# A change to a kernel

A Trainium2 kernel in raw Bass. Each change is traced through the code before it is run; then its result is given, and at the end why.

## The inputs

From the reference program:

~~~python
D_MODEL = 1024
BATCH = 1
SEQ = 256
DEPTH = 1
D_MIX = D_MODEL
ATTN_HEAD_DIM = 64
ATTN_HEADS = (D_MIX // 2) // ATTN_HEAD_DIM
ATTN_WIDTH = ATTN_HEADS * ATTN_HEAD_DIM
DILATED_PATTERNS = ((128, 1), (512, 4), (2048, 16))
ALIBI_MAX_BIAS = 8.0
HGRN_KEY_DIM = 128
HGRN_VAL_DIM = 128
HGRN_HEADS = (D_MIX - ATTN_WIDTH) // HGRN_VAL_DIM
HGRN_WIDTH = HGRN_HEADS * HGRN_VAL_DIM
HGRN_FDIM = HGRN_HEADS * HGRN_KEY_DIM
HGRN_CHUNK = 64
IN_SPLITS = (ATTN_WIDTH, ATTN_WIDTH, ATTN_WIDTH, HGRN_FDIM, HGRN_FDIM, HGRN_FDIM, HGRN_WIDTH, HGRN_WIDTH)
D_IN = 3 * ATTN_WIDTH + 3 * HGRN_FDIM + 2 * HGRN_WIDTH
N_EXPERTS = 16
CAPACITY_FACTOR = 2
D_FF_EXPERT = D_MODEL
NORM_EPS = 1e-6
NEG_INF = -1e30
HEAD_DIM = 64
D_RWKV = D_MODEL // 2
RWKV_HEADS = D_RWKV // HEAD_DIM
DECAY_LORA = 64
ICL_LORA = 64
GATE_LORA = 128
RWKV_GN_EPS = 64e-5
D_MOBA = D_MODEL // 2
MOBA_HEADS = D_MOBA // HEAD_DIM
MOBA_BLOCK = 256
MOBA_TOPK = 3
MOBA_Q_CHUNK = 32
D_SSM = D_MODEL // 2
def setup_inputs(seed=0):
    out = dict(first_inputs(seed))
    for name, value in second_inputs(seed + 1).items():
        if name != "x":
            out[name + "_2"] = value
    return out
def setup_inputs(seed=0):
    import zlib
    import numpy as np
    out = dict(_drawn_inputs(seed))
    spreads = {}
    factors = {'attn_q_norm_w': 5.498,
     'attn_k_norm_w': 5.786,
     'hgrn_lb_fwd': 4.572,
     'hgrn_lb_bwd': 6.532,
     'hgrn_out_norm_w': 3.288,
     'norm2_w': 2.838,
     'rwkv_w2_2': 5.016,
     'rwkv_a0_2': 8.0,
     'rwkv_k_k_2': 37.032,
     'rwkv_k_a_2': 5.346,
     'rwkv_ln_w_2': 34.56,
     'rwkv_ln_b_2': 64.0,
     'ssm_a_re_2': 200.0,
     'ssm_glu_b_2': 58.331,
     'gate_b_2': 4.498,
     'router_group_b_2': 19.154,
     'router_expert_b_2': 17.732,
     'ln2_b_2': 2.735,
     'ssm_a_im_2': 53.736,
     'ssm_b_re_2': 57.872,
     'ssm_b_im_2': 64.0,
     'ssm_c_re_2': 64.0,
     'ssm_c_im_2': 64.0,
     'ssm_log_dt_2': 46.176}
    for name, (base, spread) in spreads.items():
        noise = np.random.default_rng([zlib.crc32(name.encode()), seed]).standard_normal(out[name].shape)
        drawn = base * np.exp(spread * noise) if base else spread * noise
        out[name] = jnp.asarray(drawn.astype(out[name].dtype))
    for name, factor in factors.items():
        out[name] = (out[name] * factor).astype(out[name].dtype)
    return out
~~~

## The kernel

This version passes the check below. Parts that the changes do not touch are left out, as marked.

~~~python
from contextlib import ExitStack
import numpy as np
import concourse.bass as bass
from concourse import mybir
F32 = mybir.dt.float32
ALU = mybir.AluOpType
ACT = mybir.ActivationFunctionType
AXX = mybir.AxisListType.X
P = 128
SEQ = 256
NT = SEQ // P
DM = 1024
KD = DM // P
HEADS, HD = 8, 64
# ... lines 15 to 17 left out
E2, FF2 = 32, 256
NG, EPG = 4, 8
# ... lines 20 to 23 left out
SLOTS, UNIT = 6, 4096
STAYS = P + CAP
RMS_EPS, LN_EPS, GN_EPS = 1e-6, 1e-5, 64e-5
DEEPNORM_ALPHA = 2 ** 0.25
LOW = 5
# ... lines 29 to 34 stand in the diff
        a = np.asarray(a, np.float32).reshape(P, -1)
        at[name] = (sum(x.shape[1] for x in parts), a.shape[1])
# ... lines 37 to 61 left out
    put("upper", np.stack([((r >> m + 1) == (c >> m + 1)) & ((c >> m) % 2 == 1) & ((r >> m) % 2 == 0)
                           for m in range(6)], 1))
# ... lines 64 to 70 stand in the diff
    return np.ascontiguousarray(np.concatenate(parts, 1)), at
COLUMN_VECTORS = [("norm1_w", 8), ("norm2_w", 8), ("norm2_w_by_four", 8), ("q_w", 1), ("k_w", 1), ("lb", 16), ("mu_lora", 2),
# ... lines 73 to 77 left out
SHARED = {
# ... lines 79 to 104 left out
    "m2_turned": ("pg_product", 4), "m2_down": ("rw_lora_out", 3), "m2_combined": ("rw_cum", 1),
    "l1_mean": ("b2_T", 2), "l1_var": ("pu_out0", 1), "l1_out": ("ssm_bT", 1), "x2_T": ("ssm_rotated", 8),
# ... lines 107 to 112 stand in the diff
    "m2_picks": ("r2_picks", 1), "m2_gathered": ("r2_gathered", 4), "r2_group": ("ssm_gelu_sigmoid", 1), "r2_exp": ("pm_out0", 10), "r2_tokens": ("pg_out1", 2),
    "m2_tokens": ("glu_sigmoid", 1), "m2_sigmoid": ("rw_lora_act", 1), "m2_turned_out": ("rw_gate", 1),
    "m2_y1": ("rw_post", 2), "l2_ss": ("rw_sd", 1), "l2_sd": ("rw_exp", 4),
}
class Stage:
    def __init__(self, tensor=None, vector=None, scalar=None, gpsimd=None, sync=None, done=None, held=(),
                 mag=None, v=None, y=None, parts=None):
        self.parts = parts
        self.tensor, self.vector, self.scalar, self.gpsimd, self.sync = tensor, vector, scalar, gpsimd, sync
        self.done, self.held, self.mag, self.v, self.y = done, held, mag, v, y
# ... lines 123 to 128 left out
    return Stage(tensor=whole(tensor), vector=whole(vector), scalar=whole(scalar),
                 parts=(tensor, vector, scalar), **other)
# ... lines 131 to 169 left out
    return bass.AP(tensor=ap.tensor, offset=ap.offset, ap=dims)
def two_blocks(nc, D, const_at, stop=99):
# ... lines 172 to 174 left out
    def inc(name):
        while name in shared:
            name = shared[name][0]
        if name not in sems:
            sems[name] = ctx.enter_context(nc.semaphore(name))
        return sems[name]
    def count(name, n):
        base, first = 0, name
        while name in shared:
            base += shared[name][1]
            name = shared[name][0]
        return inc(first), n + base
    with ctx:
        TOTAL = 52800
        arena = ctx.enter_context(nc.sbuf_tensor("arena", [P, TOTAL], F32))
        psum = ctx.enter_context(nc.psum_tensor("psum", [P, 8, 512], F32))
# ... lines 191 to 212 left out
        row_at, a = {}, 0
# ... lines 214 to 218 left out
            return bass.AP(tensor=D["rows"].tensor, offset=a, ap=[[0, P], [1, b - a]])
# ... lines 220 to 224 left out
        def tiny(n):
            small_used[0] += n
            assert small_used[0] <= 1140, small_used
            return small[:, small_used[0] - n:small_used[0]]
        ident = const("ident")
        places2 = ctx.enter_context(nc.sbuf_tensor("places2", [1, TRIPLES + 2], mybir.dt.int32))
        x_sb = cols.take("x", NT * DM).rearrange("p (t d) -> p t d", t=NT)
        def bank(b, n=512):
            return psum[:, b, 0:n]
# ... lines 234 to 431 left out
        def attention_by_pairs(tag, src, inputs_done, out, mask, norm, qkT=None, banks_free=(), out_banks=(7, 7), second_free=(),
                               score_rows=None):
# ... lines 434 to 475 left out
            def gpsimd(pool):
                pool.wait_ge(*count("p1_out0", 4))
                for t in range(NT):
                    pool.tensor_tensor(sq.rearrange("p (t c) -> p t c", t=NT)[:, t], qk[:, t], qk[:, t], ALU.mult)\
                        .then_inc(inc(tag + "_squares"), 1)
# ... lines 481 to 504 left out
                def turn(h):
                    pe.wait_ge(*count(tag + "_probs", h + 1))
                    if norm and h >= 1:
                        pe.wait_ge(*count(tag + "_probsT", h))
                    if not norm and h >= 2:
                        pe.wait_ge(*count(tag + "_probsT", h - 1))
                    for t in range(NT):
                        for k in range(keys[t] // P):
                            o = k * SEQ + t * P - rows_from[k]
                            mm = pe.transpose(bank(turned_banks[h % 2])[:, o:o + P],
                                              sc[h % 4][:, t, k * P:(k + 1) * P], ident)
                    mm.then_inc(inc(tag + "_probs_turned"), 1)
# ... lines 517 to 581 left out
                def take_out(p):
                    dve.wait_ge(*count(tag + "_weighed", p + 1))
                    dve.tensor_copy(out[:, p], weighed(p)).then_inc(inc(tag + "_out"), 1)
# ... lines 585 to 818 left out
                dve.sem_inc(inc("hg_low"), 1)
                yield
                dve.tensor_reduce(near, low.rearrange("p (l e) -> p e l", l=LOW), AXX, ALU.add).then_inc(inc("hg_near"), 1)
# ... lines 822 to 919 left out
        hid = cols.take("e1_hid", 512)[:, 0:256]
# ... lines 921 to 930 left out
        FIRST = 4
# ... lines 932 to 972 left out
                def turn(t, half):
                    pe.wait_ge(*count("o1_out0", 2 * t + half + 1))
                    for j in range(4):
                        mm = pe.transpose(turned[2 * t + half][:, j * P:(j + 1) * P],
                                          x_sb[:, t, (4 * half + j) * P:(4 * half + j + 1) * P], ident)
                    mm.then_inc(inc("n2_turned"), 1)
# ... lines 979 to 1156 left out
            def gpsimd(pool):
                o, i = (a.rearrange("p (a h c) -> p a h c", h=2, c=2 * CAP) for a in (crossed, chosen))
                w = aff.rearrange("p t e -> p (t e)").rearrange("p (a h e) -> p a h e", h=2, e=2)
                pool.wait_ge(*count("r_chosen", 2))
                pool.wait_ge(*count("r_gathered", 2 + KD))
                for h in range(2):
                    for e in range(2):
                        c = slice(CAP * e, CAP * e + CAP)
                        last = pool.tensor_tensor(o[:, :, 1 - h, c], i[:, :, h, c], along(w[:, :, h, e], CAP, 2), ALU.mult)
                last.then_inc(inc("r_gated_crossed"), 1)
# ... lines 1167 to 1403 left out
        def ssm_tables():
# ... lines 1405 to 1410 left out
            def gpsimd(pool):
# ... lines 1412 to 1416 left out
                mul = lambda o, a, b: step(pool.tensor_tensor(o, a, b, ALU.mult))
# ... lines 1418 to 1631 left out
            def gpsimd(pool):
                for s in range(HB):
                    c, sn = flat_cos[:, 512 * s:512 * s + 512], flat_sin[:, 512 * s:512 * s + 512]
                    x, pr = xs[s % 2], prs[s % 2]
                    pool.wait_ge(*count("ssm_scanned", s + 1))
                    if s >= 2:
                        pool.wait_ge(*count("ssm_emitted", s // 2))
                    pool.tensor_tensor(pr[:, 0], x[:, 0], c, ALU.mult)
                    pool.tensor_tensor(pr[:, 1], x[:, 1], sn, ALU.mult)
                    pool.tensor_tensor(pr[:, 2], x[:, 0], sn, ALU.mult)
                    pool.tensor_tensor(pr[:, 3], x[:, 1], c, ALU.mult).then_inc(inc("ssm_products"), 1)
# ... lines 1643 to 1670 left out
        gates = half_ring[:, 6144:12288].rearrange("p (c s) -> p c s", c=3 * KD)
# ... lines 1672 to 1684 left out
        def rwkv():
# ... lines 1686 to 1710 left out
            L = take("L", 1024).rearrange("p (t g s) -> p t g s", t=NT, g=HEADS)
# ... lines 1712 to 1787 left out
            def tensor(pe):
# ... lines 1789 to 1841 left out
                def each(b0, lhs, rhs, sem, turned_in, turned_out):
                    for n, e, c2 in blocks:
                        R = rows_of((c2 + e * turned_in) % 2)
# ... lines 1845 to 1847 left out
                for m in range(1, 6):
                    if m == 1:
                        pe.wait_ge(*count("rw_inv", 1))
                        for n, c2 in [(n, c2) for n in range(HEADS) for c2 in range(2)]:
                            R = rows_of(c2)
# ... lines 1853 to 2150 left out
        assert [cols.log[f"w2_slot{s}"][0] for s in (4, 5)] == list(W2_AT[4:])
        ln_rows = {n: cols.take(n, DM) for n in ("ln1_w", "ln1_b")}
# ... lines 2153 to 2159 stand in the diff
        def load_last_ln_rows(sp):
            for n in ("ln2_w", "ln2_b"):
                sp.dma_start(ln_rows[n], row_source(n, n)).then_inc(inc("ln2_rows_loaded"), 16)
        def load_first_ln_rows(act):
            act.wait_ge(*count("o2_product", 4))
            for n in ("ln1_w", "ln1_b"):
                act.dma_start(ln_rows[n], row_source(n, n)).then_inc(inc("ln1_rows_loaded"), 16)
        def out_and_norm():
            ones = late_a.take("o2_ones", P)
# ... lines 2169 to 2171 left out
            mean_var = [tiny(2) for t in range(NT)]
            ms, sd, rs, shift, unread = tiny(NT), tiny(NT), tiny(NT), tiny(NT), tiny(1)
            raw = [bank(4, 36), bank(0, 36)]
            turned = [bank(5), bank(6), bank(7), bank(5)]
            def tensor(pe):
# ... lines 2177 to 2187 left out
                def turn(t, half):
                    pe.wait_ge(*count("o2_out0", 2 * t + half + 1))
                    if (t, half) == (1, 1):
                        pe.wait_ge(*count("x2_T", 2))
                    for j in range(4):
                        dst = bank(6) if (t, half, j // 2) == (1, 1, 1) else turned[2 * t + half]
                        mm = pe.transpose(dst[:, j * P:(j + 1) * P],
                                          x_sb[:, t, (4 * half + j) * P:(4 * half + j + 1) * P], ident)
                        if j == 3 or (t, half, j) == (1, 1, 1):
                            mm.then_inc(inc("x2_turned"), 1)
# ... lines 2198 to 2245 left out
            def vector(dve):
# ... lines 2247 to 2258 left out
                def variance(t):
                    step(dve.bn_aggr(mean_var[t], parts[t]))
                    dve.tensor_scalar(ms[:, t:t + 1], mean_var[t][:, 1:2], LN_EPS, None, ALU.add).then_inc(inc("l1_var"), 1)
# ... lines 2262 to 2270 left out
                def rows():
# ... lines 2272 to 2311 left out
        def take_tokens(act, out, k, src):
            return act.activation(out[:, k], src, ACT.Identity, scale=late["ln1_w_by_eight"][:, k:k + 1],
                                  bias=late["ln1_b_by_eight"][:, k:k + 1])
        def route2():
# ... lines 2316 to 2318 left out
            ones, upto = arena[:, a0:a0 + P], late_const("rank_upto")
# ... lines 2320 to 2351 left out
            def scalar(act):
                out_norm2.v(act)
                act.wait_ge(*count("r2_gmax", 1))
                for t in range(NT):
                    ins = act.activation(eg[:, t], lg[:, t, 0:NG], ACT.Exp, bias=gmax[:, t:t + 1], accum_out=gsum[:, t:t + 1])
                ins.then_inc(inc("r2_group"), 1)
                act.wait_ge(*count("r2_emax", 1))
                for t in range(NT):
                    ins = act.activation(weight2[:, t], em[:, t], ACT.Exp, bias=emax[:, t:t + 1])
# ... lines 2361 to 2424 left out
            def rows(dve):
# ... lines 2426 to 2429 left out
                for t in range(NT):
                    by_eight = lambda a: a.rearrange("p (q k) -> p k q", k=KD)
                    last = dve.tensor_tensor(by_eight(x_sb[:, t]), x3n[:, t].rearrange("p (k q) -> p k q", k=KD),
                                             by_eight(ln_rows["ln1_w"]), ALU.mult)
# ... lines 2434 to 2451 stand in the diff
                act.activation(self.unread, ident[:, 0:1], ACT.Sqrt)
# ... lines 2453 to 2470 stand in the diff
            PAIRS, SUBS = E2 // 2, SEQ // ROOM
            R = 2 * SUBS
# ... lines 2473 to 2478 stand in the diff
            hid = [hid2[:, FF2 * j:FF2 * (j + 1)] for j in range(2)]
            a0 = late_a.log["o2_w"][0]
            picked = [arena[:, a0 + NT * P * j:a0 + NT * P * (j + 1)] for j in range(2)]
            a0 = cols.log["ln1_w"][0]
            turned = [arena[:, a0 + 512 * j:a0 + 512 * (j + 1)] for j in range(2)]
            a0 = cols.log["ln1_b"][0]
            y_sb = arena[:, a0:a0 + DM]
            in_ps, turned_ps, y_ps = bank(4), bank(5), banks(6, 2)
            x_words = x_sb.rearrange("p t d -> p (t d)")
            pair_tokens = x_words[:, 0:KD * P].rearrange("p (k c) -> p k c", k=KD)
            pair_chosen, pair_picked = (x_words[:, KD * P + NT * P * j:KD * P + NT * P * (j + 1)] for j in range(2))
# ... lines 2490 to 2505 stand in the diff
                sp.dma_start(lone_down, src.rearrange("(p k) n -> p (k n)", p=P)).then_inc(inc("m2_lone_loaded"), 16)
            def load_early(sp):
# ... lines 2508 to 2518 left out
            def experts_of(u):
                return range(3 * u, min(3 * u + 3, E2))
# ... lines 2521 to 2525 left out
                    unit(eng, PAIRS // 2 - 1, u, u == R - 1)
            def of_unit(g, u):
# ... lines 2528 to 2563 stand in the diff
                            sp.wait_ge(*count("m2_in", g * R + (q - 1) * SUBS))
                            for h in range(2):
                                load_in(sp, 2 * q + h, g * 4 + 2 * q + h)
                            sp.wait_ge(*count("m2_down", g * R + (q - 1) * SUBS))
# ... lines 2568 to 2583 left out
            def tensor(pe):
                def turn(hid, picked):
                    by_two = hid.rearrange("p (q f) -> p f q", f=2)
                    for f in range(2):
                        pe.transpose(turned_ps[:, f * P:(f + 1) * P], by_two[:, f], ident)
                    for t in range(NT):
# ... lines 2590 to 2601 stand in the diff
                        for g, w in enumerate(groups):
                            mm = pe.matmul(in_ps[wide * g:wide * (g + 1)].rearrange("p (j n) -> p j n", j=2),
# ... lines 2604 to 2629 stand in the diff
                        pe.matmul(bank(j), residual, x_sb[:, j // 2, 512 * (j % 2):512 * (j % 2 + 1)], start=True, stop=False)
# ... lines 2631 to 2645 stand in the diff
                            mm = gather2(pe, k, y_ps[:, k * P:(k + 1) * P], chosen_of(u))
# ... lines 2647 to 2668 stand in the diff
                        into(u)
# ... lines 2670 to 2676 left out
                        if u == SPARE:
                            pe.wait_ge(*count("m2_tokens", 2 * taken))
                            gather_for(LAST)
# ... lines 2680 to 2697 stand in the diff
                        done = g * R + (u + 1)
# ... lines 2699 to 2703 left out
                        groups = [w2[2 * q], w2[2 * q + 1]]
                        for h in range(2):
                            pe.wait_ge(*count(f"m2_in_loaded{2 * q + h}", g * 16 + in_loads(2 * q + h)))
                            pe.wait_ge(*count(f"m2_down_loaded{2 * q + h}", g * 16 + 16))
                        pe.wait_ge(*count("m2_tokens", g * (2 * R) + 2 * (u + 1)))
                        products_in(tokens2[0], groups)
                        pe.wait_ge(*count("m2_hid", done))
                        turn(hid[0], picked[0])
                        pe.wait_ge(*count("m2_turned_out", done))
                        products_down(turned[0], [downs(w) for w in groups], None)
                        pe.wait_ge(*count("m2_y0", done))
                        pe.wait_ge(*count("m2_y1", done))
                        combine(turned[0], last)
                    pe.wait_ge(*count("r2_tokens", KD))
# ... lines 2718 to 2720 left out
            def scalar(act):
                def tokens_from(tokens, gathered):
                    for k in range(KD):
                        if k % 4 == 0:
                            act.wait_ge(*count("m2_gathered", gathered + k // 4 + 1))
                        ins = take_tokens(act, tokens, k, y_ps[:, k * P:(k + 1) * P])
                        if k % 4 == 3:
# ... lines 2728 to 2741 stand in the diff
                        tokens_from(tokens_of(u + 1), 2 * nth(u + 1) - 2)
                        if u == SPARE:
# ... lines 2744 to 2754 stand in the diff
                        tokens_from(tokens2[0], g * (2 * R) + 2 * u)
                        act.wait_ge(*count("m2_in", done))
                        act.activation(hid[0], in_ps[:, 0:FF2], ACT.Sigmoid).then_inc(inc("m2_sigmoid"), 1)
                        act.wait_ge(*count("m2_turned", done))
                        act.activation(turned[0], turned_ps, ACT.Copy).then_inc(inc("m2_turned_out"), 1)
                        act.wait_ge(*count("m2_down", done))
                        act.activation(y_sb[:, 512:1024], y_ps[:, 512:1024], ACT.Copy).then_inc(inc("m2_y1"), 1)
# ... lines 2762 to 2764 left out
            def vector(dve):
                step = vchain(dve)
                def multiply(hid, done):
                    dve.wait_ge(*count("m2_sigmoid", done))
                    dve.tensor_tensor(hid, hid, in_ps[:, 0:FF2], ALU.mult).then_inc(inc("m2_silu"), 1)
                    dve.wait_ge(*count("m2_silu", done))
                    dve.tensor_tensor(hid, hid, in_ps[:, FF2:2 * FF2], ALU.mult).then_inc(inc("m2_hid"), 1)
                def take_out(done):
                    dve.wait_ge(*count("m2_down", done))
                    dve.tensor_copy(y_sb[:, 0:512], y_ps[:, 0:512]).then_inc(inc("m2_y0"), 1)
# ... lines 2775 to 2782 left out
                def few(dve):
# ... lines 2784 to 2787 left out
                    for u in range(LAST + 1):
                        if u + 1 < LAST:
                            choose(dve, chosen2[(u + 1) % 2], u + 1).then_inc(inc("m2_picks"), 1)
                            dve.wait_ge(*count("m2_picks", nth(u + 1)))
                            weigh(u + 1)
                        if u == SPARE:
# ... lines 2794 to 2805 stand in the diff
                        done = g * R + (u + 1)
# ... lines 2807 to 2809 left out
                        multiply(hid[0], done)
# ... lines 2811 to 2822 stand in the diff
        def store(sp):
# ... lines 2824 to 2830 stand in the diff
        @block.sync
# ... lines 2832 to 2859 left out
        def _(dve):
            norm1.vector(dve)
            ssm_par.vector(dve)
            bounds, gates, levels, spots, hgrn_rows = hgrn2.parts[1]
# ... lines 2864 to 2921 left out
        def _(pool):
            attention1.gpsimd(pool)
# ... lines 2924 to 2929 stand in the diff
    from concourse.bass_utils import run_bass_kernel_spmd
# ... lines 2931 to 2950 left out
    rows = {
# ... lines 2952 to 2979 left out
    D = {n: nc.dram_tensor("in_" + n, v.shape, F32, kind="ExternalInput").ap() for n, v in arrays.items()}
    D["out"] = nc.dram_tensor("out", (SEQ, DM), F32, kind="ExternalOutput").ap()
# ... lines 2982 to 2984 left out
~~~

## The check

Each version is built for the chip and then run in the instruction-level simulator with its race detector on. The run must end, and the outputs must be finite and agree with the reference within bounds. A version can fail by a data race, a semaphore race, a deadlock, NaN or inf, wrong values, a read of memory that it has not written, or a refusal by the build. The simulator fills memory that was never written with NaN and refuses most reads of bytes that still belong to an earlier tile.

## Change 1, to the kernel above

~~~diff
--- before.py
+++ after.py
@@ -29,6 +29,7 @@
 TRIPLES = (E2 - 2) // 3
 W2_SLOTS = 6
 W2_AT = (0, 6144, 12288, 18432, 42560, 36416)
+W2_SLOT = [e % W2_SLOTS for e in range(3 * TRIPLES - 3)] + [0, 1, 2] + [3, 4]
 def shape_constants():
     parts, at = [], {}
     def put(name, a):
@@ -64,7 +65,7 @@
     put("numbers", np.broadcast_to(np.arange(1, SEQ + 1), (P, SEQ)))
     c = np.arange(4 * HALF_ROOM)
     put("triple_numbers", np.broadcast_to(c % HALF_ROOM + 1 + HALF_ROOM * (c // HALF_ROOM == 0), (P, 4 * HALF_ROOM)))
-    w2_at = np.array([W2_AT[e % W2_SLOTS] for e in range(3 * TRIPLES)]).reshape(TRIPLES, 3)
+    w2_at = np.array([W2_AT[W2_SLOT[e]] for e in range(3 * TRIPLES)]).reshape(TRIPLES, 3)
     put("w2_first", np.broadcast_to(w2_at[:, 0], (P, TRIPLES)))
     put("w2_from_first", np.broadcast_to((w2_at - w2_at[:, 0:1]).reshape(-1), (P, 3 * TRIPLES)))
     put("rank_upto", i[:, None] <= i[None, :])
@@ -107,6 +108,11 @@
     "r2_gmax": ("ssm_scanned", 8), "r2_emax": ("ssm_y", 4), "r2_chosen": ("ssm_gelu_inner", 1),
     "r2_begin": ("pg_out0", 2), "l1_scale": ("glu_out", 1),
     "r2_picks": ("rw_lora", 1), "r2_done": ("rw_pre", 2), "m2_equal": ("rw_decay", 1),
+    "l2_parts_loaded": ("const_again", 16), "l2_spread": ("hg_raw_used", 2), "l2_row": ("hg_projected", 6),
+    "m2_half_down": ("hg_low", 1), "m2_half0": ("hg_near", 1), "m2_half1": ("rw_first_row", 1),
+    "l2_shift": ("r_weighted", 1), "l2_normal": ("r_gated_crossed", 1), "l2_weighted": ("ssm_params", 1),
+    "l2_last_out": ("ssm_dt", 1), "m2_gates_loaded0": ("n2_rs", 1), "m2_gates_loaded1": ("ssm_half", 1),
+    "m2_half_loaded0": ("ssm_sines", 1), "m2_half_loaded1": ("rw_more_rows_loaded", 16),
     "m2_silu": ("rw_ms", 1), "m2_hid": ("rw_bonus", 1), "m2_y0": ("rw_cum_before", 1),
     "m2_added": ("rw_scaled", 1), "l2_mean": ("rw_T", 8), "l2_var": ("rw_products_out", 10),
     "l2_out": ("rw_inv", 6), "l1_ss": ("pu_out1", 1), "l1_sd": ("pr_out0", 7),
@@ -2153,7 +2159,7 @@
         lone_down = cols.take("lone_down", 2048)
         w2 = [arena[:, a:a + 6144] for a in W2_AT]
         for j, n in enumerate(("ln2_w", "ln2_b")):
-            ln_rows[n] = w2[4][:, DM * j:DM * (j + 1)]
+            ln_rows[n] = w2[5][:, DM * j:DM * (j + 1)]
         def load_ln_rows(act):
             act.wait_ge(*count("mg_T", KD // 2))
             act.dma_start(numbers, D["consts"][:, n_const:]).then_inc(inc("ln_rows_loaded"), 16)
@@ -2434,18 +2440,17 @@
                 step(last)
                 dve.tensor_tensor(x_sb, x_sb, along(ln_rows["ln1_b"], NT, 1), ALU.add)
                 dve.tensor_scalar(residual, ident, DEEPNORM_ALPHA, None, ALU.mult).then_inc(inc("r2_rows"), 1)
-            return Stage(tensor=tensor, vector=vector, scalar=scalar, parts=(None, rows, None))
+            return Stage(tensor=tensor, vector=vector, scalar=scalar, v=ones, parts=(None, rows, None))
         routing2 = route2()
         class Finish:
             def __init__(self):
                 self.parts = [tiny(12) for t in range(NT)]
                 self.mean_var = [tiny(2) for t in range(NT)]
-                self.ms, self.sd, self.rs, self.unread = tiny(NT), tiny(NT), tiny(NT), tiny(1)
-            def statistics(self, dve, t):
+                self.ms, self.sd, self.rs, self.unread, self.shift = tiny(NT), tiny(NT), tiny(NT), tiny(1), tiny(1)
+            def half_statistics(self, dve, t, n):
+                return dve.bn_stats(self.parts[t][:, 6 * n:6 * n + 6], bank(2 * t + n))
+            def variance(self, dve, t):
                 step = vchain(dve)
-                for n in range(2):
-                    last = dve.bn_stats(self.parts[t][:, 6 * n:6 * n + 6], bank(2 * t + n))
-                step(last)
                 step(dve.bn_aggr(self.mean_var[t], self.parts[t]))
                 dve.tensor_scalar(self.ms[:, t:t + 1], self.mean_var[t][:, 1:2], LN_EPS, None, ALU.add).then_inc(inc("l2_var"), 1)
             def scalar(self, act):
@@ -2453,18 +2458,29 @@
                 for t in range(NT):
                     act.wait_ge(*count("l2_var", t + 1))
                     act.activation(self.sd[:, t:t + 1], self.ms[:, t:t + 1], ACT.Sqrt).then_inc(inc("l2_sd"), 1)
+                act.wait_ge(*count("l2_shift", 1))
+                act.activation(x_sb[:, 1, 512:1024], bank(3), ACT.Identity, scale=self.rs[:, 1:2], bias=self.shift)\
+                   .then_inc(inc("l2_normal"), 1)
+            def gpsimd(self, pool):
+                c = slice(512, 1024)
+                pool.wait_ge(*count("l2_normal", 1))
+                pool.tensor_tensor(x_sb[:, 1, c], x_sb[:, 1, c], ln_rows["ln2_w"][:, c], ALU.mult).then_inc(inc("l2_weighted"), 1)
+                pool.wait_ge(*count("l2_weighted", 1))
+                pool.tensor_tensor(x_sb[:, 1, c], x_sb[:, 1, c], ln_rows["ln2_b"][:, c], ALU.add).then_inc(inc("l2_last_out"), 1)
             def rows(self, dve):
                 step = vchain(dve)
-                dve.wait_ge(*count("ln2_rows_loaded", 32))
                 for t in range(NT):
                     dve.wait_ge(*count("l2_sd", t + 1))
                     step(dve.reciprocal(self.rs[:, t:t + 1], self.sd[:, t:t + 1]))
-                    for n in range(2):
+                    if t == 1:
+                        dve.scalar_tensor_tensor(self.shift, self.mean_var[1][:, 0:1], -1.0, self.rs[:, 1:2], ALU.mult, ALU.mult)\
+                           .then_inc(inc("l2_shift"), 1)
+                    for n in range(2 - t):
                         c = slice(512 * n, 512 * n + 512)
-                        dve.scalar_tensor_tensor(x_sb[:, t, c], bank(2 * t + n), self.mean_var[t][:, 0:1], ln_rows["ln2_w"][:, c],
+                        dve.scalar_tensor_tensor(bank(2 * t + n), bank(2 * t + n), self.mean_var[t][:, 0:1], ln_rows["ln2_w"][:, c],
                                                  ALU.subtract, ALU.mult).then_inc(inc("l2_scaled"), 1)
                         dve.wait_ge(*count("l2_scaled", 2 * t + n + 1))
-                        dve.scalar_tensor_tensor(x_sb[:, t, c], x_sb[:, t, c], self.rs[:, t:t + 1], ln_rows["ln2_b"][:, c],
+                        dve.scalar_tensor_tensor(x_sb[:, t, c], bank(2 * t + n), self.rs[:, t:t + 1], ln_rows["ln2_b"][:, c],
                                                  ALU.mult, ALU.add).then_inc(inc("l2_out"), 1)
         finish = Finish()
         def experts2():
@@ -2473,6 +2489,7 @@
             LAST = TRIPLES
             SPARE = 2
             nth = lambda u: SPARE + 2 if u == LAST else u if u <= SPARE + 1 else u + 1
+            turn_number = lambda u: u if u < LAST - 1 else 2 * LAST - 1 - u
             gates_up = lambda a: a[:, 0:4096].rearrange("p (j k n) -> p k j n", j=2, k=KD)
             downs = lambda a: a[:, 4096:6144].rearrange("p (k n) -> p k n", k=2)
             LONE = 3 * TRIPLES
@@ -2490,16 +2507,30 @@
             tokens_of = lambda u: pair_tokens if u == LAST else tokens2[u % 2]
             chosen_of = lambda u: pair_chosen if u == LAST else chosen2[u % 2]
             picked_of = lambda u: pair_picked if u == LAST else picked[u % 2]
-            def load_in(sp, s, e, parts=(0, 1)):
+            row_parts = x_words[:, KD * P + 2 * NT * P:KD * P + 2 * NT * P + 512]
+            def load_row_parts(sp):
+                for j, (n, c) in enumerate((("ln2_w", 0), ("ln2_w", 512), ("ln2_b", 0), ("ln2_b", 512))):
+                    src = bass.AP(tensor=D["rows"].tensor, offset=row_at[n][0] + c, ap=[[0, 1], [1, 512]])
+                    sp.dma_start(row_parts[32 * j:32 * j + 1], src).then_inc(inc("l2_parts_loaded"), 16)
+            def load_in(sp, s, e, parts=(0, 1), sem=None):
                 words = slice(2048 * parts[0], 2048 * parts[-1] + 2048)
                 src = D["expert_w_in_2"][bass.ds(e, 1)].rearrange("o p n -> (o p) n")
-                sp.dma_start(w2[s][:, words], src[:, words]).then_inc(inc(f"m2_in_loaded{s}"), 16)
+                sp.dma_start(w2[s][:, words], src[:, words]).then_inc(inc(sem or f"m2_in_loaded{s}"), 16)
             IN_TWO_LOADS = (3, 6, 7, 8)
+            load_order = [*range(LONE - 3), LONE, LONE + 1, *range(LONE - 3, LONE)]
             def in_loads(e):
-                return 16 * sum(2 if v in IN_TWO_LOADS else 1 for v in range(e % W2_SLOTS, e + 1, W2_SLOTS))
+                before = [v for v in load_order[:load_order.index(e) + 1] if W2_SLOT[v] == W2_SLOT[e]]
+                return 16 * sum(2 if v in IN_TWO_LOADS else 1 for v in before)
+            def down_loads(e):
+                return 16 * sum(W2_SLOT[v] == W2_SLOT[e] and v != LONE for v in load_order[:load_order.index(e) + 1])
             def load_down(sp, s, e):
                 src = D["expert_w_down_2"][bass.ds(e, 1)].rearrange("o d n -> (o d) n")
                 sp.dma_start(w2[s][:, 4096:6144], src.rearrange("(p k) n -> p (k n)", p=P)).then_inc(inc(f"m2_down_loaded{s}"), 16)
+            def load_half_down(sp, s, e, n):
+                c = slice(512 * n, 512 * n + 512)
+                src = D["expert_w_down_2"][bass.ds(e, 1)].rearrange("o d n -> (o d) n")
+                sp.dma_start(downs(w2[s])[:, :, c], src.rearrange("(p k) n -> p k n", p=P)[:, :, c])\
+                  .then_inc(inc(f"m2_half_loaded{n}"), 16)
             def load_lone(sp):
                 sp.wait_ge(*count("o2_product", 4))
                 src = D["expert_w_down_2"][bass.ds(LONE, 1)].rearrange("o d n -> (o d) n")
@@ -2528,36 +2559,39 @@
                 return g * 2 + u // SUBS, u % SUBS, u // SUBS
             def sync(sp):
                 def few(sp):
-                    def ins(u):
-                        if u == 2:
-                            sp.wait_ge(*count("m2_gate", 1))
-                            for e in experts_of(u):
-                                load_in(sp, e % W2_SLOTS, e, (0,))
-                            sp.wait_ge(*count("m2_in", 1))
-                            for e in experts_of(u):
-                                load_in(sp, e % W2_SLOTS, e, (1,))
-                            return
-                        sp.wait_ge(*count("m2_in", u - 1))
+                    def ins(u, after):
+                        sp.wait_ge(*count("m2_in", after))
                         for e in experts_of(u):
-                            load_in(sp, e % W2_SLOTS, e)
-                    def outs(u):
-                        sp.wait_ge(*count("m2_down", u - 1))
+                            load_in(sp, W2_SLOT[e], e)
+                    def ins_by_halves(u, first, second, gates=None):
+                        sp.wait_ge(*count(*first))
+                        for e in experts_of(u):
+                            load_in(sp, W2_SLOT[e], e, (0,), gates)
+                        sp.wait_ge(*count(*second))
+                        for e in experts_of(u):
+                            load_in(sp, W2_SLOT[e], e, (1,))
+                    def outs(u, after):
+                        sp.wait_ge(*count("m2_down", after))
                         for e in experts_of(u):
                             if e != LONE:
-                                load_down(sp, e % W2_SLOTS, e)
-                    for u in range(2, LAST - 2):
-                        ins(u)
-                        outs(u)
-                    for u in (LAST - 2, LAST - 1):
-                        ins(u)
-                    outs(LAST - 2)
-                    ins(LAST)
-                    outs(LAST - 1)
-                    outs(LAST)
-                    sp.wait_ge(*count("m2_in", LAST))
-                    load_last_ln_rows(sp)
+                                load_down(sp, W2_SLOT[e], e)
+                    ins_by_halves(2, ("m2_gate", 1), ("m2_in", 1))
+                    outs(2, 1)
+                    for u in range(3, LAST - 2):
+                        ins(u, u - 1)
+                        outs(u, u - 1)
+                    load_row_parts(sp)
+                    ins(LAST - 2, LAST - 3)
+                    ins_by_halves(LAST, ("m2_in", LAST - 2), ("m2_in", LAST - 2), "m2_gates_loaded0")
+                    outs(LAST - 2, LAST - 3)
+                    outs(LAST, LAST - 2)
+                    ins_by_halves(LAST - 1, ("m2_in", LAST - 1), ("m2_in", LAST - 1), "m2_gates_loaded1")
+                    sp.wait_ge(*count("m2_down", LAST - 1))
+                    for n in range(2):
+                        for e in experts_of(LAST - 1):
+                            load_half_down(sp, W2_SLOT[e], e, n)
                 def many(sp):
-                    sp.wait_ge(*count("m2_in_loaded4", 16))
+                    sp.wait_ge(*count("m2_in_loaded5", 16))
                     load_last_ln_rows(sp)
                     with sp.Fori(1, PAIRS // 2) as g:
                         for q in range(2):
@@ -2590,12 +2624,12 @@
                         mm = pe.transpose(turned_ps[:, (2 + t) * P:(3 + t) * P], picked[:, t * P:(t + 1) * P], ident)
                     mm.then_inc(inc("m2_turned"), 1)
                 def combine(turned, last):
-                    for t in range(NT):
-                        for n in range(2):
+                    for n in range(2):
+                        for t in range(NT):
                             mm = pe.matmul(bank(2 * t + n), turned[:, (2 + t) * P:(3 + t) * P],
                                            y_sb[:, 512 * n:512 * (n + 1)], start=False, stop=last)
-                        if last:
-                            mm.then_inc(inc("m2_combined"), 1)
+                            if last:
+                                mm.then_inc(inc("m2_combined"), 1)
                 def products_in(tokens, groups):
                     wide = P // len(groups)
                     for k in range(KD):
@@ -2604,26 +2638,33 @@
                                            tokens[:, k, wide * g:wide * (g + 1)], gates_up(w)[:, k],
                                            start=(k == 0), stop=(k == KD - 1))
                     mm.then_inc(inc("m2_in"), 1)
+                def half_products_in(tokens, groups, j, first=False):
+                    wide = P // len(groups)
+                    for k in range(KD):
+                        if first:
+                            pe.wait_ge(*count("r2_tokens", k + 1))
+                        for g, w in enumerate(groups):
+                            mm = pe.matmul(in_ps[wide * g:wide * (g + 1), FF2 * j:FF2 * (j + 1)],
+                                           tokens[:, k, wide * g:wide * (g + 1)],
+                                           gates_up(w)[:, k, j], start=(k == 0), stop=(k == KD - 1))
+                    return mm
                 def first_products_in(tokens, groups):
-                    for j in range(2):
-                        for k in range(KD):
-                            if j == 0:
-                                pe.wait_ge(*count("r2_tokens", k + 1))
-                            for g, w in enumerate(groups):
-                                mm = pe.matmul(in_ps[32 * g:32 * (g + 1), FF2 * j:FF2 * (j + 1)], tokens[:, k, 32 * g:32 * (g + 1)],
-                                               gates_up(w)[:, k, j], start=(k == 0), stop=(k == KD - 1))
-                        mm.then_inc(inc(("m2_gate", "m2_in")[j]), 1)
+                    half_products_in(tokens, groups, 0, True).then_inc(inc("m2_gate"), 1)
+                    half_products_in(tokens, groups, 1).then_inc(inc("m2_in"), 1)
                 def products_down(turned, groups, tokens_taken):
-                    wide = P // len(groups)
                     for n in range(2):
                         if tokens_taken:
                             pe.wait_ge(*count("m2_tokens", 2 * tokens_taken - 1 + n))
-                        for f in range(2):
-                            for g, w in enumerate(groups):
-                                mm = pe.matmul(y_ps[wide * g:wide * (g + 1), 512 * n:512 * (n + 1)],
-                                               turned[:, f * P + wide * g:f * P + wide * (g + 1)],
-                                               w[:, f, 512 * n:512 * (n + 1)], start=(f == 0), stop=(f == 1))
+                        mm = half_products_down(turned, groups, n)
                     mm.then_inc(inc("m2_down"), 1)
+                def half_products_down(turned, groups, n):
+                    wide = P // len(groups)
+                    for f in range(2):
+                        for g, w in enumerate(groups):
+                            mm = pe.matmul(y_ps[wide * g:wide * (g + 1), 512 * n:512 * (n + 1)],
+                                           turned[:, f * P + wide * g:f * P + wide * (g + 1)],
+                                           w[:, f, 512 * n:512 * (n + 1)], start=(f == 0), stop=(f == 1))
+                    return mm
                 def begin_sums(pe):
                     pe.wait_ge(*count("r2_rows", 1))
                     for j in range(4):
@@ -2631,15 +2672,24 @@
                 def few(pe):
                     def weights_of(u):
                         if u == LAST:
-                            return [w2[e % W2_SLOTS] for e in experts_of(u)]
+                            return [w2[W2_SLOT[e]] for e in experts_of(u)]
                         at = pe.value_load(places2[:, u:u + 1], min_val=0, max_val=max(W2_AT))
-                        return [arena[:, bass.ds(at, 6144)], *(w2[e % W2_SLOTS] for e in experts_of(u))]
+                        return [arena[:, bass.ds(at, 6144)], *(w2[W2_SLOT[e]] for e in experts_of(u))]
+                    def in_loaded(u):
+                        for e in experts_of(u):
+                            pe.wait_ge(*count(f"m2_in_loaded{W2_SLOT[e]}", in_loads(e)))
                     def into(u):
                         if u:
                             pe.wait_ge(*count("m2_tokens", 2 * nth(u)))
-                        for e in experts_of(u):
-                            pe.wait_ge(*count(f"m2_in_loaded{e % W2_SLOTS}", in_loads(e)))
+                        in_loaded(u)
                         (products_in if u else first_products_in)(tokens_of(u), groups[u])
+                    def gates_of(u):
+                        pe.wait_ge(*count("m2_tokens", 2 * nth(u)))
+                        pe.wait_ge(*count(f"m2_gates_loaded{LAST - u}", 16 * len(experts_of(u))))
+                        half_products_in(tokens_of(u), groups[u], 0)
+                    def ups_of(u):
+                        in_loaded(u)
+                        half_products_in(tokens_of(u), groups[u], 1).then_inc(inc("m2_in"), 1)
                     def gather_for(u):
                         pe.wait_ge(*count("m2_picks", nth(u)))
                         for k in range(KD):
@@ -2647,22 +2697,36 @@
                             if k % 4 == 3:
                                 mm.then_inc(inc("m2_gathered"), 1)
                     def turn_of(u):
-                        pe.wait_ge(*count("m2_hid", u + 1))
-                        turn(hid[u % 2], picked_of(u))
+                        pe.wait_ge(*count("m2_hid", turn_number(u) + 1))
+                        turn(hid[turn_number(u) % 2], picked_of(u))
                     def out_of(u, tokens_taken):
-                        pe.wait_ge(*count("m2_turned_out", u + 1))
+                        pe.wait_ge(*count("m2_turned_out", turn_number(u) + 1))
                         for e in experts_of(u):
                             if e != LONE:
-                                pe.wait_ge(*count(f"m2_down_loaded{e % W2_SLOTS}", 16 * (e // W2_SLOTS + 1)))
+                                pe.wait_ge(*count(f"m2_down_loaded{W2_SLOT[e]}", down_loads(e)))
                         weights = [downs(w) for w in groups[u]]
                         if u == LAST:
                             pe.wait_ge(*count("m2_lone_loaded", 16))
                             weights[0] = lone_down.rearrange("p (k n) -> p k n", k=2)
-                        products_down(turned[u % 2], weights, tokens_taken)
+                        products_down(turned[turn_number(u) % 2], weights, tokens_taken)
                     def add(u):
-                        pe.wait_ge(*count("m2_y0", u + 1))
-                        pe.wait_ge(*count("m2_y1", u + 1))
-                        combine(turned[u % 2], u == LAST)
+                        pe.wait_ge(*count("m2_y0", turn_number(u) + 1))
+                        pe.wait_ge(*count("m2_y1", turn_number(u) + 1))
+                        combine(turned[turn_number(u) % 2], False)
+                    def spread_rows(name):
+                        j = 2 * ("ln2_w", "ln2_b").index(name)
+                        for h in range(2):
+                            r = slice(32 * (j + h), 32 * (j + h) + 1)
+                            mm = pe.matmul(y_ps[:, 512 * h:512 * h + 512], routing2.v[r], row_parts[r], start=True, stop=True)
+                        mm.then_inc(inc("l2_spread"), 1)
+                    def last_half(u, n):
+                        pe.wait_ge(*count(f"m2_half_loaded{n}", 16 * len(experts_of(u))))
+                        half_products_down(turned[turn_number(u) % 2], [downs(w) for w in groups[u]], n).then_inc(inc("m2_half_down"), 1)
+                    def add_half(u, n):
+                        pe.wait_ge(*count(f"m2_half{n}", 1))
+                        for t in range(NT):
+                            pe.matmul(bank(2 * t + n), turned[turn_number(u) % 2][:, (2 + t) * P:(3 + t) * P],
+                                      y_sb[:, 512 * n:512 * (n + 1)], start=False, stop=True).then_inc(inc("m2_combined"), 1)
                     groups = {}
                     for u in range(LAST - 1):
                         groups[u] = weights_of(u)
@@ -2680,18 +2744,29 @@
                             taken = nth(LAST)
                         if u < LAST - 2:
                             out_of(u, taken)
-                    groups[LAST - 1] = weights_of(LAST - 1)
-                    into(LAST - 1)
-                    out_of(LAST - 2, nth(LAST - 1))
+                    for u in (LAST, LAST - 1):
+                        groups[u] = weights_of(u)
+                    pe.wait_ge(*count("l2_parts_loaded", 64))
+                    pe.wait_ge(*count("m2_tokens", 2 * nth(LAST - 1)))
+                    spread_rows("ln2_w")
+                    gates_of(LAST)
+                    ups_of(LAST)
+                    pe.wait_ge(*count("l2_row", 2))
+                    spread_rows("ln2_b")
+                    pe.wait_ge(*count("l2_row", 4))
+                    out_of(LAST - 2, None)
+                    turn_of(LAST)
+                    add(LAST - 2)
+                    gates_of(LAST - 1)
+                    out_of(LAST, None)
+                    ups_of(LAST - 1)
+                    add(LAST)
                     turn_of(LAST - 1)
-                    add(LAST - 2)
-                    groups[LAST] = weights_of(LAST)
-                    into(LAST)
-                    out_of(LAST - 1, None)
-                    turn_of(LAST)
-                    add(LAST - 1)
-                    out_of(LAST, None)
-                    add(LAST)
+                    pe.wait_ge(*count("m2_turned_out", LAST + 1))
+                    last_half(LAST - 1, 0)
+                    add_half(LAST - 1, 0)
+                    last_half(LAST - 1, 1)
+                    add_half(LAST - 1, 1)
                 def many(pe):
                     def unit(pe, g, u, last):
                         pair, sub, q = of_unit(g, u)
@@ -2728,14 +2803,21 @@
                             ins.then_inc(inc("m2_tokens"), 1)
                 def few(act):
                     def sigmoid(u):
-                        act.wait_ge(*count("m2_in", u + 1))
-                        act.activation(hid[u % 2], in_ps[:, 0:FF2], ACT.Sigmoid).then_inc(inc("m2_sigmoid"), 1)
+                        n = turn_number(u)
+                        act.wait_ge(*count("m2_in", n + 1))
+                        act.activation(hid[n % 2], in_ps[:, 0:FF2], ACT.Sigmoid).then_inc(inc("m2_sigmoid"), 1)
                     def take_turned(u):
-                        act.wait_ge(*count("m2_turned", u + 1))
-                        act.activation(turned[u % 2], turned_ps, ACT.Copy).then_inc(inc("m2_turned_out"), 1)
+                        n = turn_number(u)
+                        act.wait_ge(*count("m2_turned", n + 1))
+                        act.activation(turned[n % 2], turned_ps, ACT.Copy).then_inc(inc("m2_turned_out"), 1)
                     def take_out(u):
-                        act.wait_ge(*count("m2_down", u + 1))
+                        act.wait_ge(*count("m2_down", turn_number(u) + 1))
                         act.activation(y_sb[:, 512:1024], y_ps[:, 512:1024], ACT.Copy).then_inc(inc("m2_y1"), 1)
+                    def take_rows(j):
+                        act.wait_ge(*count("l2_spread", j + 1))
+                        for h in range(2):
+                            act.activation(ln_rows[("ln2_w", "ln2_b")[j]][:, 512 * h:512 * h + 512], y_ps[:, 512 * h:512 * h + 512],
+                                           ACT.Copy).then_inc(inc("l2_row"), 1)
                     for u in range(LAST - 1):
                         sigmoid(u)
                         take_turned(u)
@@ -2744,11 +2826,16 @@
                             tokens_from(tokens_of(LAST), 2 * nth(LAST) - 2)
                         if u < LAST - 2:
                             take_out(u)
-                    for u in (LAST - 1, LAST):
-                        sigmoid(u)
-                        take_out(u - 1)
-                        take_turned(u)
+                    take_rows(0)
+                    sigmoid(LAST)
+                    take_rows(1)
+                    take_out(LAST - 2)
+                    take_turned(LAST)
                     take_out(LAST)
+                    sigmoid(LAST - 1)
+                    take_turned(LAST - 1)
+                    act.wait_ge(*count("m2_half_down", 2))
+                    act.activation(y_sb[:, 512:1024], y_ps[:, 512:1024], ACT.Copy).then_inc(inc("m2_half1"), 1)
                 def many(act):
                     def unit(act, g, u, last):
                         done = g * R + (u + 1)
@@ -2794,12 +2881,15 @@
                             choose_pair(pair_chosen, PAIRS - 1, 0).then_inc(inc("m2_picks"), 1)
                             dve.wait_ge(*count("m2_picks", nth(LAST)))
                             weigh_pair(pair_picked, pair_chosen, PAIRS - 1)
+                        if u == LAST:
+                            take_out(LAST)
                         multiply(hid[u % 2], u + 1)
                         if u < LAST - 2:
                             take_out(u + 1)
-                        elif u > LAST - 2:
+                        elif u == LAST - 1:
                             take_out(u)
-                    take_out(LAST + 1)
+                    dve.wait_ge(*count("m2_half_down", 1))
+                    dve.tensor_copy(y_sb[:, 0:512], y_ps[:, 0:512]).then_inc(inc("m2_half0"), 1)
                 def many(dve):
                     def unit(dve, g, u, last):
                         pair, sub, q = of_unit(g, u)
@@ -2811,12 +2901,17 @@
                         take_out(done)
                     dve.wait_ge(*count("r2_gathered", KD // 2))
                     pair_units(dve, unit)
+                    dve.wait_ge(*count("ln2_rows_loaded", 32))
                 dve.wait_ge(*count("r2_done", 1))
                 routing2.parts[1](dve)
                 either(dve, few, many)
-                for t in range(NT):
-                    dve.wait_ge(*count("m2_combined", t + 1))
-                    finish.statistics(dve, t)
+                for n in range(2):
+                    for t in range(NT):
+                        dve.wait_ge(*count("m2_combined", 2 * n + t + 1))
+                        last = finish.half_statistics(dve, t, n)
+                        if n:
+                            step(last)
+                            finish.variance(dve, t)
                 finish.rows(dve)
             return Stage(tensor=tensor, vector=vector, scalar=scalar, sync=sync, parts=(load_early,))
         moe2 = experts2()
@@ -2824,7 +2919,7 @@
             for t in range(NT):
                 for n in range(2):
                     c = slice(512 * n, 512 * n + 512)
-                    sp.wait_ge(*count("l2_out", 2 * t + n + 1))
+                    sp.wait_ge(*count(*(("l2_last_out", 1) if t and n else ("l2_out", 2 * t + n + 1))))
                     sp.dma_start(D["out"][t * P:(t + 1) * P, c], x_sb[:, t, c]).then_inc(inc("out_stored"), 16)
             sp.wait_ge(*count("out_stored", 64))
         block = ctx.enter_context(nc.Block())
@@ -2924,6 +3019,7 @@
             routing.gpsimd(pool)
             ssm_tab.gpsimd(pool)
             ssm_scan.gpsimd(pool)
+            finish.gpsimd(pool)
         return cols
 def kernel(**inputs):
     import concourse.bacc as bacc
~~~

### Trace

1. Hunks in order.
   - `W2_SLOT` replaces `e % W2_SLOTS`, in the `w2_at` constants too.
   - `SHARED` gains l2_* and m2_half*/m2_gates* names.
   - `ln_rows["ln2_*"]` moves from `w2[4]` to `w2[5]`.
   - `routing2.v = ones`.
   - `Finish` gains `shift`, an ACT part and a Pool part for `x_sb[:, 1, 512:1024]`. DVE scales in place in PSUM banks 0 to 2.
   - `turn_number`, `row_parts`, `load_order` and `load_half_down` are new, and the sync order is new.
   - `combine` runs n outside t with four increments. PE, ACT and DVE run triple LAST before LAST-1.
   - `many` waits on slot 5. The statistics go by halves. The store waits on `l2_last_out`. Pool calls `finish.gpsimd`.

2. Slots. E2 = 32, so TRIPLES = LAST = 10 and LONE = 30. `W2_SLOT` has 27 entries e % 6, then 27, 28, 29 on 0, 1, 2 and 30, 31 on 3, 4. Triple 7 (21 to 23) sits on 3, 4, 5 and triple 8 on 0, 1, 2. So LAST replaces triple 7, triple 9 replaces triple 8, and slot 5 is free after triple 7. The list length is 32 and every index used exists.

3. Turn numbers. u below 9 keeps u; LAST gets 9 and LAST-1 gets 10. `m2_in`, `m2_hid`, `m2_turned` and `m2_down` then reach 10 for LAST. Triple 9 reaches 11 on the first three and uses `m2_half_down` in place of the last.

4. Are loads overwriting weights still being read? `ins(8, 7)` waits `m2_in` 7, the end of triple 6's reads. LAST's input loads wait `m2_in` 8, triple 7. `outs(LAST, LAST - 2)` waits `m2_down` 8, triple 7 again, and loads only e=31. Triple 9's inputs wait `m2_in` 9, triple 8; its down halves wait `m2_down` 9, which `out_of(LAST - 2)` raises. The dynamically placed group lies in the same triple's slots. Each overwrite is ordered.

5. Load counts. Slot 0 for e=27: loads 0, 6 (two), 12, 18, 24, and the second half of 27, giving 7·16, which `in_loads` also gives. Slot 3 for e=30: 3 (two), 9, 15, 21, 30, so 6·16. `down_loads(31)`: 4, 10, 16, 22, 31, so 80. Gates use `m2_gates_loaded{LAST - u}`, 32 for LAST and 48 for triple 9. Each waits for the full total, so an early part of a later DMA cannot fill it.

6. `m2_gates_loaded0/1` and `m2_half_loaded0` put DMA increments on semaphores whose base is 1 (`n2_rs`, `ssm_half`, `ssm_sines`). The Trainium skill's DMA page asks for a dedicated semaphore, zero at first DMA use. `count` adds the base, so the arithmetic is 1 + 32, 1 + 48 and 1 + 48. Whether the builder refuses it is not shown; this stays open as a risk. Printed bases that can be compared agree: `hg_low`, `hg_near` and `r_gated_crossed` show one increment each. The others, and any hidden second user of those bases, lie in left-out lines.

7. `row_parts` covers x_words 1536:2048; pair_tokens is 0:1024 and the pair buffers 1024:1536, so it ends exactly at 2048. `begin_sums` reads these words through `x_sb[:, 1, 512:1024]`. SP issues `load_row_parts` after `m2_down` 6, raised by PE behind the first adds; the call to `begin_sums` in `few` is left out, though sums must begin before any add. The four DMAs go to partitions 0, 32, 64, 96, and `l2_parts_loaded` 64 demands all four.

8. `spread_rows`: K = 1, `routing2.v[r]` against `row_parts[r]` at the same start partition, output banks 6 and 7, a different bank for each of the two row tiles of one call. The tile positions 0/32/64/96 are legal. Bank reuse: `m2_tokens` 20 (nth(9) = 10) shows that ACT has taken the gather. Does `ones` still hold ones? Its location and later writers are left out; nothing printed overwrites it by name (`picked` lies at `o2_w`).

9. PE tail run by hand. spread w; gates and ups of LAST after `turn_of(8)` waited `m2_hid` 9 (that call is left out of the loop body), so bank 4 is free; `m2_in` 10. ACT: rows(0), sigmoid(LAST), rows(1); PE waits `l2_row` 2, spreads b, waits 4, `out_of(8)` gives `m2_down` 9. DVE at u=9: multiply(hid[1], 10), then `take_out(9)`. PE `turn_of(LAST)` needs `m2_hid` 10: supplied. `add(8)` needs y0 and y1 at 9: DVE and ACT supply them. `gates_of(9)` overwrites bank 4 after `m2_hid` 10. `out_of(LAST)` gives `m2_down` 10; `ups_of(9)` gives `m2_in` 11.
   DVE at u=10 does `take_out(10)` before multiply(hid[0], 11); ACT takes out LAST before sigmoid(9). PE `add(LAST)` asks y0 and y1 at 10, then `turn_of(9)` asks `m2_hid` 11. No cycle appears.

10. Buffer reuse there. turned[1] is rewritten for LAST after `add(7)`, turned[0] for triple 9 after `add(8)`, both behind `m2_turned`. Bank 5 is rewritten after `m2_turned_out` 10. y_sb is rewritten after `m2_down` 10, which PE raises past `add(8)`'s matmuls; matmuls complete in program order by the Trainium skill's TensorE page.

11. Last halves. `last_half(9, 0)` writes bank 6 and DVE copies it; PE waits `m2_half0` before adding. Bank 7 follows, and ACT waits `m2_half_down` 2. DVE's wait of 1 can only be met by the first increment, since the second lies behind `m2_half0`. `m2_combined` 1 to 4 covers banks 0, 2, 1, 3, matching `2 * n + t + 1` and `bank(2 * t + n)`. `many`'s combine uses the same order.

12. ln2 rows. ACT writes `w2[5]` words 0:2048 after triple 7's input products, which precede `l2_spread` on PE. DVE reads them after `m2_combined`, behind PE's wait on `l2_row` 4. In `many`, `m2_in_loaded5` 16 precedes the load, and DVE waits `ln2_rows_loaded` 32 in its branch.

13. Finish. shift = -mean·rs, its input secured by `step(dve.reciprocal(...))`. ACT computes rs·y + shift from bank 3 while DVE uses banks 0 to 2, so no bank collision. The DVE operations have one PSUM tensor input and fp32 output, legal. `l2_scaled` and `l2_out` reach 3, as their waits ask. Pool touches SBUF only, with `l2_weighted` between its two steps and `l2_normal` before. ACT's write over `row_parts` comes long after the spread. The store's fourth piece waits `l2_last_out`. The `tiny` total gains one word under an unchanged assert of 1140; its sum cannot be formed.

14. Weighing: no printed ordering or value fault was found. The riskiest new access is the `ones`/`row_parts` spread, closed by `pe.wait_ge(*count("l2_parts_loaded", 64))` and the `m2_tokens` wait. The residue is hidden semaphore bases and the lifetime of `ones`. A pass is expected; failing that, a semaphore fault in a shared base or a refusal.

Verdict before the run: it passes the check (chance of passing: 77 in 100).

### Result

The version passed the check. It also gave the right result on a Trainium2 chip.

## Why change 1 passed

A near version failed with a data race:

~~~text
PsumBankConflict: PSUM bank conflict (core 0): Activation READ(psum) and the earlier DVE READ(psum) both use PSUM bank 6, partitions 0-31, and nothing orders them: the earlier instruction is DVE instruction #794 and engine Activation is only synchronized with DVE instructions through #793.
Prior Instruction I-9194 : DVE TensorCopy wait:S[hg_low]>=2 out=[dt.float32@arena_set+49728:[[52800, 128], [1, 256]]] in=[dt.float32@psum_set+3072:[[4096, 128], [1, 256]]]  update:S[hg_near]++1
[cut]
~~~

From that version to this one (the hunks that bear on the fault; 2 others are left out):

~~~diff
--- before.py
+++ after.py
@@ -2724,6 +2724,5 @@
                         half_products_down(turned[turn_number(u) % 2], [downs(w) for w in groups[u]], n).then_inc(inc("m2_half_down"), 1)
                     def add_half(u, n):
-                        pe.wait_ge(*count("m2_half0", n + 1))
-                        pe.wait_ge(*count("m2_half1", n + 1))
+                        pe.wait_ge(*count(f"m2_half{n}", 1))
                         for t in range(NT):
                             pe.matmul(bank(2 * t + n), turned[turn_number(u) % 2][:, (2 + t) * P:(3 + t) * P],
@@ -2820,8 +2819,4 @@
                             act.activation(ln_rows[("ln2_w", "ln2_b")[j]][:, 512 * h:512 * h + 512], y_ps[:, 512 * h:512 * h + 512],
                                            ACT.Copy).then_inc(inc("l2_row"), 1)
-                    def take_half(n):
-                        act.wait_ge(*count("m2_half_down", n + 1))
-                        c = slice(512 * n + 256, 512 * n + 512)
-                        act.activation(y_sb[:, c], y_ps[:, c], ACT.Copy).then_inc(inc("m2_half1"), 1)
                     for u in range(LAST - 1):
                         sigmoid(u)
@@ -2840,6 +2835,6 @@
                     sigmoid(LAST - 1)
                     take_turned(LAST - 1)
-                    take_half(0)
-                    take_half(1)
+                    act.wait_ge(*count("m2_half_down", 2))
+                    act.activation(y_sb[:, 512:1024], y_ps[:, 512:1024], ACT.Copy).then_inc(inc("m2_half1"), 1)
                 def many(act):
                     def unit(act, g, u, last):
@@ -2894,14 +2889,6 @@
                         elif u == LAST - 1:
                             take_out(u)
-                    for n in range(2):
-                        dve.wait_ge(*count("m2_half_down", n + 1))
-                        c = slice(512 * n, 512 * n + 256)
-                        dve.tensor_copy(y_sb[:, c], y_ps[:, c]).then_inc(inc("m2_half0"), 1)
-                        for t in range(NT):
-                            dve.wait_ge(*count("m2_combined", 2 * n + t + 1))
-                            last = finish.half_statistics(dve, t, n)
-                            if n:
-                                step(last)
-                                finish.variance(dve, t)
+                    dve.wait_ge(*count("m2_half_down", 1))
+                    dve.tensor_copy(y_sb[:, 0:512], y_ps[:, 0:512]).then_inc(inc("m2_half0"), 1)
                 def many(dve):
                     def unit(dve, g, u, last):
~~~

The easiest place to break was the split of the last triple's output between DVE and ACT. Here each PSUM bank has one reader: DVE copies `y_ps[:, 0:512]`, which is bank 6, after `m2_half_down` 1, and ACT copies `y_ps[:, 512:1024]`, bank 7, after `m2_half_down` 2. `add_half` then waits on `count(f"m2_half{n}", 1)`, one producer per half.

In the near version both engines read each half: DVE took `slice(512 * n, 512 * n + 256)` and ACT `slice(512 * n + 256, 512 * n + 512)`, each after the same `m2_half_down` value. The columns are disjoint, but both lie in bank 6 for n = 0. The message says so: a DVE TensorCopy of 256 columns from `psum_set+3072` (6 × 512), waiting on `hg_low` (the base of `m2_half_down`) and updating `hg_near` (the base of `m2_half0`), and an Activation read of the same bank with nothing ordering the two.

The rule comes from the message and from the Trainium skill's PSUM page: two engines on one bank and quadrant collide, read against read included. This version keeps them on different banks, so DVE and ACT need no mutual order. It ran clean in the simulator and on a chip.

The trace in hindsight. Step 11 decided it: `last_half(9, 0)` writes bank 6 "and DVE copies it", "Bank 7 follows, and ACT waits `m2_half_down` 2". It gave each bank its one reader, without naming the bank-collision rule there; step 13 applied that rule to bank 3.

Step 3 holds: triple 9 reaches 11 on `m2_in`, `m2_hid` and `m2_turned`, three of the four listed, and only `m2_down` is replaced, by `m2_half_down`. 

The result settles step 6's doubt about DMA increments on bases of 1, and for this run step 8's about `ones`. Steps 6, 7, 8, 9 and 13 rested partly on left-out lines.

To carry over. When a PSUM result is split between two engines to shorten a tail, check that the two parts share no bank and quadrant, or that a wait orders the two accesses; disjoint columns of one bank and quadrant still collide, even for two reads.
